# A change to a kernel

A Trainium2 kernel in raw Bass. Each change is traced through the code before it is run; then its result is given, and at the end why.

## The inputs

From the reference program:

~~~python
D_MODEL = 2048
BATCH = 1
SEQ = 256
DEPTH = 2
HEAD_DIM = 128
N_HEADS = D_MODEL // HEAD_DIM
H_DIFF = N_HEADS // 4
H_FOX = (N_HEADS - H_DIFF) // 2
H_DIL = N_HEADS - H_FOX - H_DIFF
DIFF_QK_DIM = HEAD_DIM // 2
DIFF_V_DIM = HEAD_DIM
DIL_PATTERNS = ((128, 1), (512, 4), (2048, 16))
Q_BLOCK = 128
NUM_BUCKETS = 32
MAX_DISTANCE = 2048
D_FF = 4 * D_MODEL
N_MOD = 6
RMS_EPS = 1e-6
FOX_QKV = 3 * H_FOX * HEAD_DIM
DIL_QKV = 3 * H_DIL * HEAD_DIM
DIFF_QK = 4 * H_DIFF * DIFF_QK_DIM
DIFF_V = H_DIFF * DIFF_V_DIM
P_IN = FOX_QKV + H_FOX + DIL_QKV + DIFF_QK + DIFF_V
SPLIT_IDX = [FOX_QKV, FOX_QKV + H_FOX, FOX_QKV + H_FOX + DIL_QKV, FOX_QKV + H_FOX + DIL_QKV + DIFF_QK]
kernel_name = "hybrid_fox_dilated_diff_adaln"
_drawn_inputs = setup_inputs
def setup_inputs(seed: int = 0) -> dict:
    key = jax.random.key(seed)
    ks = jax.random.split(key, 18)
    f32 = jnp.float32
    nrm = lambda k, shape, s: jax.random.normal(k, shape, f32) * s
    return {
        "x": nrm(ks[0], (BATCH, SEQ, D_MODEL), 1.0),
        "c": nrm(ks[1], (BATCH, D_MODEL), 1.0),
        "w_ada": nrm(ks[2], (DEPTH, D_MODEL, N_MOD * D_MODEL), 0.5 * D_MODEL ** -0.5),
        "b_ada": nrm(ks[3], (DEPTH, N_MOD * D_MODEL), 0.02),
        "norm1_g": 1.0 + nrm(ks[4], (DEPTH, D_MODEL), 0.05),
        "w_in": nrm(ks[5], (DEPTH, D_MODEL, P_IN), D_MODEL ** -0.5),
        "b_forget": 2.0 + nrm(ks[6], (DEPTH, H_FOX), 0.5),
        "lambda_q1": nrm(ks[7], (DEPTH, DIFF_QK_DIM), 0.1),
        "lambda_k1": nrm(ks[8], (DEPTH, DIFF_QK_DIM), 0.1),
        "lambda_q2": nrm(ks[9], (DEPTH, DIFF_QK_DIM), 0.1),
        "lambda_k2": nrm(ks[10], (DEPTH, DIFF_QK_DIM), 0.1),
        "diff_subln_g": 1.0 + nrm(ks[11], (DEPTH, DIFF_V_DIM), 0.05),
        "w_out": nrm(ks[12], (DEPTH, D_MODEL, D_MODEL), D_MODEL ** -0.5),
        "norm2_g": 1.0 + nrm(ks[13], (DEPTH, D_MODEL), 0.05),
        "w_mlp1": nrm(ks[14], (DEPTH, D_MODEL, D_FF), D_MODEL ** -0.5),
        "w_mlp2": nrm(ks[15], (DEPTH, D_FF, D_MODEL), D_FF ** -0.5),
        "rel_table": nrm(ks[16], (NUM_BUCKETS, H_DIL + H_DIFF), 0.5),
        "final_norm_g": 1.0 + nrm(ks[17], (D_MODEL,), 0.05),
    }
def setup_inputs(seed=0):
    import zlib
    import numpy as np
    out = dict(_drawn_inputs(seed))
    spreads = {}
    factors = {'lambda_q1': 3.587,
     'lambda_k1': 5.643,
     'lambda_q2': 8.0,
     'lambda_k2': 7.144,
     'diff_subln_g': 4.45}
    for name, (base, spread) in spreads.items():
        noise = np.random.default_rng([zlib.crc32(name.encode()), seed]).standard_normal(out[name].shape)
        drawn = base * np.exp(spread * noise) if base else spread * noise
        out[name] = __import__('jax').numpy.asarray(drawn.astype(out[name].dtype))
    for name, factor in factors.items():
        out[name] = (out[name] * factor).astype(out[name].dtype)
    return out
~~~

## The kernel

This version passes the check below. Parts that the changes do not touch are left out, as marked.

~~~python
from contextlib import ExitStack
import math
import numpy as np
import concourse.bass as bass
from concourse import mybir
F32 = mybir.dt.float32
F32R = mybir.dt.float32r
ALU = mybir.AluOpType
ACT = mybir.ActivationFunctionType
AX_X = mybir.AxisListType.X
P = 128
D = 2048
S = 256
DEPTH = 2
TB = S // P
KT = D // P
HD = 128
H_FOX, H_DIL, H_DIFF = 6, 6, 4
DQK = 64
# ... lines 20 to 23 left out
TOP = 3e38
NB = H_DIL + H_DIFF
NUM_BUCKETS, MAX_DISTANCE = 32, 2048
N = 512
CH = 8
RING = 4
GROUPS = 48
FF0 = 16
PART = 1024
PAIRS = 8
# ... lines 34 to 37 left out
PAIR_A, PAIR_B, PAIR_T = 0, 2, 4
NORM_BANKS = (4, 5, 2, 3, 6, 7, 4, 5)
B_T, B_Y, B_M = 4, 6, 7
# ... lines 41 to 48 stand in the diff
OUT_ORDER = ([(j, k) for j in (0, 1) for k in range(6)] + [(j, k) for j in (0, 1) for k in (6, 7)]
             + [(j, k) for j in (2, 3) for k in range(CH)])
# ... lines 51 to 76 left out
def trunk(nc, x, c, w_ada, b_ada, norm1_g, w_in, b_forget, lambda_q1, lambda_k1, lambda_q2, lambda_k2,
          diff_subln_g, w_out, norm2_g, w_mlp1, w_mlp2, rel_table, final_norm_g,
          hot, kinds, causal, tri, ident, flip, out):
    with ExitStack() as ctx:
# ... lines 81 to 83 left out
        def sem(name):
            return ctx.enter_context(nc.semaphore(name))
        x_res = sb("x_res", [P, TB, D])
        h_hi, h_lo = sb("h_hi", [P, KT, S], F32R), sb("h_lo", [P, KT, S], F32R)
        u_hi, u_lo = sb("u_hi", [P, KT, S], F32R), sb("u_lo", [P, KT, S], F32R)
        gate = sb("gate", [P, D])
# ... lines 90 to 93 left out
        area = sb("area", [P, 7168])
        bias = sb("bias", [P, NB, S])
        ident_sb, tri_sb = sb("ident_sb", [P, P]), sb("tri_sb", [P, P])
# ... lines 97 to 99 left out
        mods = sb("mods", [P, 2, 2, KT])
        gsc = sb("gsc", [P, KT])
# ... lines 102 to 111 left out
        ps = ctx.enter_context(nc.psum_tensor("ps", [P, 8, 512], F32))
# ... lines 113 to 115 left out
        f_row = area[:, 5376:5632]
        f_one = area[:, 4864:5376].rearrange("p (a n) -> p a n", a=2)
        pair_bias = f_one
# ... lines 119 to 125 stand in the diff
        squares = area[:, 1024:2560], area[:, 2560:3072]
        xn = area[:, 4096:6144].rearrange("p (b t n) -> p b t n", b=2, t=TB)
        h32 = area[:, 6144:7168].rearrange("p (b n) -> p b n", b=2)
# ... lines 129 to 140 left out
        w_used = sem("w_used")
# ... lines 142 to 145 left out
        mod_summed = sem("mod_summed")
        mod_out = sem("mod_out")
        out_act = sem("out_act")
        out_dve = sem("out_dve")
        gated_done = sem("gated_done")
        x_first = sem("x_first")
        sq_done = sem("sq_done")
        stat_sum, stat_ms, stat_rstd = sem("stat_sum"), sem("stat_ms"), sem("stat_rstd")
# ... lines 154 to 160 stand in the diff
        f_turned, f_tok, f_sums, f_copied, f_masked = (sem(k) for k in (
            "f_turned", "f_tok", "f_sums", "f_copied", "f_masked"))
        qk_turned, qk_copied = sem("qk_turned"), sem("qk_copied")
        scored, z_done, exp_done, rden_done, rlam_done, first_scaled, p_done = (sem(k) for k in (
            "scored", "z_done", "exp_done", "rden_done", "rlam_done", "first_scaled", "p_done"))
        p_turned, p_copied, y_done, y_hi, y_lo = (sem(k) for k in ("p_turned", "p_copied", "y_done", "y_hi", "y_lo"))
        ysq_done, yms_done, yrs_done, yn_done, yn_turned, y32_done = (sem(k) for k in (
# ... lines 168 to 174 stand in the diff
        bias_mm, dist_mm, dist_out, dist_saved, flipped_in, bias_out, lam_dot, lam_exp, lam_diff, lam_done = (sem(k) for k in (
            "bias_mm", "dist_mm", "dist_out", "dist_saved", "flipped_in", "bias_out", "lam_dot", "lam_exp", "lam_diff", "lam_done"))
        bias_taken, stood, stood_pool = sem("bias_taken"), sem("stood"), sem("stood_pool")
        y_final, s_out = sem("y_final"), sem("s_out")
        scratch = nc.dram_tensor("bias_by_distance", (NB, 383), F32).ap()
        blocks = bass.AP(tensor=scratch.tensor, offset=scratch.offset, ap=[[1, P], [383, NB], [1, S]])
        def tiles0(l):
# ... lines 182 to 190 stand in the diff
            def load_chunk(q, s, sources):
                sp.wait_ge(w_split, q + 1)
                for lo, width, src in sources:
                    sp.dma_start(w_raw[:, s, :, lo:lo + width], src).then_inc(w_landed[s], 32 // len(sources))
            def load_tile(layer, t, k, col):
                sp.wait_ge(a_done, t + 1)
                sp.dma_start(ada_raw[:, k % 4, :], w_ada[layer, k * P:(k + 1) * P, bass.ds(col, PART)])\
                  .then_inc(a_landed[k % 4], 16)
            def group(q, sources, before, tiles, loaded=0):
                for c in range(loaded, CH):
                    load_chunk(q + c, c % RING, sources(c))
                    counts, first, tile = before if c < 4 else tiles
                    at = c + 4 if c < 4 else c - 4
                    for n in range(first + sum(counts[:at]), first + sum(counts[:at + 1])):
                        tile(n)
# ... lines 206 to 246 left out
            for l in range(DEPTH):
# ... lines 248 to 251 left out
                t0 = tiles0(l)
# ... lines 253 to 266 left out
                group(chunk_no(l, 11), two(wi, COL_DIFF + 512 + S, COL_DIFF + 1024 + S), none, (TILES_11, 0, tile_c))
                tiles_c = TILES_11 + TILES_OUT
                for s, (j, k) in enumerate(OUT_ORDER):
# ... lines 270 to 290 stand in the diff
                t, j = n % TB, n // TB
                sp.wait_ge(y_final, n + 1)
                sp.dma_start(out[0, t * P:(t + 1) * P, N * j:N * j + N], x_res[:, t, N * j:N * j + N]).then_inc(s_out, 16)
            sp.wait_ge(s_out, 16 * 4 * TB)
        @block.gpsimd
        def _(pool):
            pool.sem_inc(w_split, RING)
            pool.sem_inc(w_used, RING)
# ... lines 299 to 305 left out
            def start_part(n, slot, free, layer, col):
                if free is not None:
                    pool.wait_ge(mod_summed, free)
                    pool.sem_inc(stood_pool, 1)
                pool.memset(ada_acc[:, slot, :], 0.0).then_inc(acc_zeroed, 1)
                pool.wait_ge(acc_zeroed, n + 1)
                pool.dma_start(ada_acc[0:1, slot, :], b_ada[layer:layer + 1, bass.ds(col, PART)]).then_inc(acc_bias[slot], 16)
# ... lines 313 to 319 left out
            for l in range(DEPTH):
                n0 = tiles0(l) // 16
# ... lines 322 to 327 left out
                with pool.Fori(0, 3) as i:
                    start_part(n0 + 1 + i, 1, n0 + 1 + i, l, 3 * D + PART * i)
                start_part(n0 + 4, 0, n0 + 3, l, 2 * D + PART)
                start_part(n0 + 5, 1, n0 + 4, l, 4 * D + PART)
# ... lines 332 to 345 stand in the diff
        def _(act):
            def round_chunk(q, s, turn):
                act.wait_ge(w_landed[s], 32 * turn)
                act.wait_ge(w_used, q + 1)
                act.activation(w_hi[:, s], w_raw[:, s], ACT.Copy).then_inc(w_rounded, 1)
            def group(l, g, side, take_out, last=False):
# ... lines 352 to 363 left out
            def mod_row(n, col):
                act.wait_ge(mod_summed, n + 1)
                act.activation(gate[:, bass.ds(col, N)], ps[:, B_Y, :], ACT.Copy)
                act.activation(gate[:, bass.ds(col + N, N)], ps[:, B_M, :], ACT.Copy).then_inc(mod_out, 1)
# ... lines 368 to 371 left out
            def qk_copy(pair, scale):
                act.wait_ge(qk_turned, pair + 1)
                act.activation(q_t, ps[:, B_T, :], ACT.Copy, scale=scale)
                act.activation(k_t, ps[:, B_T + 1, :], ACT.Copy).then_inc(qk_copied, 1)
            def exps(pair, maps):
                act.wait_ge(z_done, pair + 1)
                for m in range(maps):
                    for b in range(TB):
                        r = z[:, m, P * b:P + 2 * P * b]
                        last = act.activation(r, r, ACT.Exp, scale=-1.0, bias=low[:, 2 * m + b:2 * m + b + 1],
                                              accum_out=den[:, 2 * m + b:2 * m + b + 1])
                last.then_inc(exp_done, 1)
            def p_copy(pair):
                act.wait_ge(p_turned, pair + 1)
                act.activation(p_t[:, 0, :], ps[:, B_T, 0:384], ACT.Copy)
                act.activation(p_t[:, 1, :], ps[:, B_T + 1, 0:384], ACT.Copy).then_inc(p_copied, 1)
# ... lines 388 to 391 left out
            def y_squares(pair):
                act.wait_ge(y_done, pair + 1)
                for m in range(4):
                    last = act.activation(y32[:, m * P:(m + 1) * P], ps[:, B_Y, m * P:(m + 1) * P], ACT.Square,
                                          accum_out=yss[:, m:m + 1])
                last.then_inc(ysq_done, 1)
            def y_gain(l, n, k):
                act.wait_ge(yn_turned, n + 1)
                act.activation(y32, ps[:, B_M, :], ACT.Copy, scale=sub_col[:, l:l + 1]).then_inc(y32_done, 1)
                act.wait_ge(y32_done, n + 1)
                act.activation(u_hi[:, k:k + 2, :], y32.rearrange("p (a n) -> p a n", a=2), ACT.Copy).then_inc(y_hi, 1)
            def squares_ahead(n, groups):
                act.wait_ge(out_dve, groups)
                for t in range(TB):
                    if t:
                        act.wait_ge(sq_done, 4 * n + 1)
                    act.activation(squares[0], x_res[:, t, 0:3 * N], ACT.Square, accum_out=ssq[:, t, 0:1]).then_inc(sq_done, 1)
            def squares_rest(n, firsts, groups):
                for t in range(TB):
                    if t == 0:
                        act.wait_ge(x_first, firsts)
                    else:
                        act.wait_ge(out_dve, groups)
                    act.wait_ge(sq_done, 4 * n + 2 + t)
                    act.activation(squares[1], x_res[:, t, 3 * N:D], ACT.Square, accum_out=ssq[:, t, 1:2]).then_inc(sq_done, 1)
# ... lines 417 to 431 stand in the diff
            act.activation(cols[:], ps[:, B_T, 0:80], ACT.Copy).then_inc(cols_done, 1)
            act.wait_ge(lam_dot, 1)
# ... lines 434 to 445 left out
            for n in range(4):
                if n == 3:
                    for s in range(RING):
                        round_chunk(s, s, 1)
                mod_column(n, mods[:, 0, n // 2, 8 * (n % 2):8 * (n % 2) + 8])
# ... lines 451 to 458 stand in the diff
                    act.activation(wf_hi[:], wf_raw[:], ACT.Copy).then_inc(wf_rounded, 1)
                def log_forget():
# ... lines 461 to 463 left out
                    act.activation(fe, fa, ACT.Exp, scale=-1.0).then_inc(f_e, 1)
                    act.wait_ge(f_e, l + 1)
                    act.activation(fl, fe, ACT.Ln, bias=1.0).then_inc(f_l, 1)
# ... lines 467 to 474 left out
                with act.Fori(0, 3) as i:
# ... lines 476 to 478 left out
                    group(l, 3 * i + 2, mixer(2 * i + pair0, 2 * i), lambda: qkv_out(l, 3 * i + 2, 2, PAIR_B))
                    group(l, 3 * i + 3, mixer(2 * i + (pair0 + 1), 2 * i + H_FOX), lambda: qkv_out(l, 3 * i + 3, 0, PAIR_A))
                    mods2 = mods[:, 1].rearrange("p a k -> p (a k)")
# ... lines 482 to 500 stand in the diff
                    for j in range(8):
                        def squared():
                            for b in range(2):
                                u = 8 * f + (2 * (j - 1) + b)
                                act.wait_ge(relu_turned, u + 1)
                                act.wait_ge(u_split, u + 1)
                                act.activation(u32[:, b, :], ps[:, B_T + b, :], ACT.Square).then_inc(u32_done, 1)
                                act.wait_ge(u32_done, u + 1)
# ... lines 509 to 511 left out
                        def relu():
                            act.wait_ge(w_used, 8 * CH * i + (RING + chunk_no(l, FF0) + 8 * CH * first + CH * (j + 1)))
                            bank = PAIR_A if j % 2 == 0 else PAIR_B
# ... lines 515 to 538 stand in the diff
                dve.wait_ge(w_rounded, q + 1)
                dve.tensor_tensor(w_lo[:, s], w_raw[:, s], w_hi[:, s].bitcast(F32), ALU.subtract).then_inc(w_split, 1)
            def sum_tile(t, k, slot, parts):
                dve.wait_ge(a_landed[k % 4], 4 * t + 16 * (k // 4 + 1))
                if k == 0:
                    dve.wait_ge(acc_bias[slot], 16 * parts)
                dve.wait_ge(a_done, t + k + 4)
                dve.scalar_tensor_tensor(out=ada_acc[:, slot, :], in0=ada_raw[:, k % 4, :], scalar=cols[:, k:k + 1],
                                         in1=ada_acc[:, slot, :], op0=ALU.mult, op1=ALU.add).then_inc(a_done, 1)
            def group(l, g, counts, tile, side, take_out, last=False):
# ... lines 549 to 580 left out
            def diff_weights(l, pair, n):
# ... lines 582 to 592 left out
                for m in range(2):
                    for b in range(TB):
                        at = slice(P * b, P + 2 * P * b)
                        last = dve.scalar_tensor_tensor(out=z[:, m, at], in0=z[:, 2 + m, at],
# ... lines 597 to 603 left out
            def y_norm(n):
                dve.wait_ge(ysq_done, n + 1)
                dve.tensor_scalar(yms[:], yss[:], 1.0 / HD, EPS, ALU.mult, ALU.add).then_inc(yms_done, 1)
                dve.wait_ge(yrs_done, n + 1)
                for m in range(4):
                    last = dve.tensor_scalar(y32[:, m * P:(m + 1) * P], ps[:, B_Y, m * P:(m + 1) * P], yrs[:, m:m + 1],
                                             None, ALU.mult)
                last.then_inc(yn_done, 1)
            def y_split_diff(pair, k):
# ... lines 613 to 619 stand in the diff
                for t in range(TB):
# ... lines 621 to 627 stand in the diff
                dve.wait_ge(sq_done, 4 * n + 4)
                dve.tensor_tensor(ssum[:], ssq[:, :, 0], ssq[:, :, 1], ALU.add).then_inc(stat_sum, 1)
                dve.wait_ge(stat_sum, n + 1)
                dve.tensor_scalar(msq[:], ssum[:], 1.0 / D, EPS, ALU.mult, ALU.add).then_inc(stat_ms, 1)
            def scale_piece(n, s):
                if s == 0:
                    dve.wait_ge(stat_rstd, n + 1)
                if s >= 2:
                    dve.wait_ge(xt_done, 8 * n + 2 * s - 2)
                for t in range(TB):
                    last = dve.tensor_scalar(xn[:, s % 2, t, :], x_res[:, t, N * s:N * s + N], rstd[:, t:t + 1],
                                             None, ALU.mult)
                last.then_inc(xn_done, 1)
            def gain_scale(n, parts):
                dve.wait_ge(mod_out, parts)
                gain = cols[:, 16 + 32 * (n % 2) + KT * (n // 2):32 + 32 * (n % 2) + KT * (n // 2)]
# ... lines 644 to 650 stand in the diff
            def norm(n, parts):
                gain_scale(n, parts)
# ... lines 653 to 657 left out
            dve.wait_ge(s_lam, 16 * 4 * DEPTH)
            for a in range(2):
                for l in range(DEPTH):
                    last = dve.tensor_tensor_reduce(lam_junk[:, 2 * a + l], lam_sb[:, 2 * a, l], lam_sb[:, 2 * a + 1, l],
# ... lines 662 to 672 left out
            for t in range(START_TILES):
# ... lines 674 to 679 left out
                    scale_piece(0, 1)
                if t in range(54, 54 + RING):
# ... lines 682 to 688 stand in the diff
                else:
                    gain_scale(0, n0)
# ... lines 691 to 709 left out
                with dve.Fori(0, 3) as i:
                    def tile_b(first):
                        return lambda m: sum_tile(16 * i + (t0 + 16), first + m, 1, i + (in1 + 1))
                    def own_rows():
                        dve.wait_ge(f_copied, l + 1)
                        for a in range(2):
                            last = dve.tensor_scalar(f_one[0:H_FOX, a, :], f_row[0:H_FOX, :],
# ... lines 717 to 729 left out
                def tile_c(m):
                    if m < 16:
                        sum_tile(t0 + 64, m, 0, in0 + 2)
                    else:
# ... lines 734 to 764 stand in the diff
                                u, k = 8 * f + (2 * (j - 1) + b), 4 * (j - 1) + 2 * b
                                dve.wait_ge(u_rounded, u + 1)
# ... lines 767 to 806 stand in the diff
                else:
                    for i in range(2):
                        quarter(2, i)
            norm_stats(2 * DEPTH)
            dve.wait_ge(s_fin, 16)
            dve.wait_ge(stat_rstd, 2 * DEPTH + 1)
# ... lines 813 to 818 left out
        def _(pe):
# ... lines 820 to 829 left out
            def group(q, hi, lo, bank, side={}, ahead={}):
                for c in range(CH):
                    if c in ahead:
                        ahead[c]()
                    multiply(q + c, c % RING, c, hi, lo, bank, c == 0, c == CH - 1)
                    if c in side:
                        side[c]()
            def sum_columns(n, slot):
                pe.wait_ge(a_done, 16 * n + 20)
                if not (isinstance(n, int) and n == 0):
                    pe.wait_ge(mod_out, n)
                for m in range(8):
                    mm = pe.matmul(ps[:, B_M, m:m + 1], ada_acc[:, slot, m * P:(m + 1) * P], ones[:, 0:1], start=True, stop=True)
                mm.then_inc(mod_summed, 1)
            def sum_rows(n, slot):
                pe.wait_ge(a_done, 16 * n + 20)
                pe.wait_ge(mod_out, n)
                pe.matmul(ps[:, B_Y, :], ones[:, 0:P], ada_acc[:, slot, 0:N], start=True, stop=True)
                pe.matmul(ps[:, B_M, :], ones[:, 0:P], ada_acc[:, slot, N:2 * N], start=True, stop=True).then_inc(mod_summed, 1)
            def turn_piece(n, s, parts):
                pe.wait_ge(xn_done, 4 * n + s + 1)
# ... lines 851 to 857 stand in the diff
                            col = (2 * u + a) * P
                            mm = pe.transpose(ps[:, NORM_BANKS[2 * s + u], a * S + t * P:a * S + (t + 1) * P],
                                              xn[:, s % 2, t, col:col + P], ident_sb[:])
                    mm.then_inc(xt_done, 1)
            def need_h(n):
                return {c: (lambda c=c: pe.wait_ge(h_split, 8 * n + c + 1)) for c in range(CH)}
            def turn_qk(pair, outs, q, k):
                pe.wait_ge(out_act, outs)
                for b, (slot, col) in enumerate((q, k)):
                    for a in range(2):
                        for t in range(TB):
                            mm = pe.transpose(ps[:, B_T + b, a * S + t * P:a * S + (t + 1) * P],
# ... lines 870 to 900 left out
            def turn_p(pair):
                pe.wait_ge(p_done, pair + 1)
                for a in range(2):
                    for n in range(3):
                        mm = pe.transpose(ps[:, B_T + a, n * P:(n + 1) * P], z[:, a, n * P:(n + 1) * P], ident_sb[:])
                mm.then_inc(p_turned, 1)
# ... lines 907 to 922 left out
            def turn_y(n):
                pe.wait_ge(yn_done, n + 1)
                for m in range(4):
                    mm = pe.transpose(ps[:, B_M, m * P:(m + 1) * P], y32[:, m * P:(m + 1) * P], ident_sb[:])
                mm.then_inc(yn_turned, 1)
# ... lines 928 to 943 left out
            for l in range(DEPTH):
# ... lines 945 to 973 left out
                with pe.Fori(0, 3) as i:
# ... lines 975 to 987 left out
                    group(q + 2 * CH, h_hi, h_lo, PAIR_T, {6: shift_scale})
                pair = pair0 + 6
# ... lines 990 to 999 stand in the diff
                    bank = PAIR_A if j % 2 == 0 else PAIR_B
                    if k == 0:
                        if j < 2:
# ... lines 1003 to 1048 stand in the diff
    import concourse.bacc as bacc
    from concourse.bass_utils import run_bass_kernel_spmd
    nc = bacc.Bacc("TRN2", target_bir_lowering=False, num_devices=1)
# ... lines 1052 to 1059 left out
~~~

## The check

Each version is built for the chip and then run in the instruction-level simulator with its race detector on. The run must end, and the outputs must be finite and agree with the reference within bounds. A version can fail by a data race, a semaphore race, a deadlock, NaN or inf, wrong values, a read of memory that it has not written, or a refusal by the build. The simulator fills memory that was never written with NaN and refuses most reads of bytes that still belong to an earlier tile.

## Change 1, to the kernel above

~~~diff
--- before.py
+++ after.py
@@ -41,8 +41,9 @@
 TILES_0, TILES_1 = [1] * 8, [2] * 4 + [0] * 4
 TILES_B = [[1] * 6 + [0] * 2, [1] * 6 + [0] * 2, [1] * 4 + [0] * 4]
 TILES_11 = [1] * 6 + [0] * 2
-TILES_OUT = [1] * 10 + [0] * 6 + [1] * 8 + [2] * 4 + [0] * 4
-TILES_GATE2, TILES_NEXT = [1, 0, 1, 0] + [0] * 4, [1] * 4 + [0] * 4
+TILES_OUT = [1] * 10 + [0] * 2 + [1] * 16 + [0] * 4
+TILES_GATE2 = [[1] * 6 + [0] * 2, [1] * 5 + [0] * 3, [1] * 5 + [0] * 3] * 2 + [[0] * 8] * 2
+TILES_NEXT = [1] * 4 + [0] * 4
 START_TILES = 64
 OWN_TILES = 128
 PARTS = (START_TILES + OWN_TILES) // 16 * DEPTH
@@ -119,7 +120,6 @@
         p_t = area[:, 5632:6400].rearrange("p (a n) -> p a n", a=2)
         y32 = area[:, 6400:6912]
         fx, fa, fe, fl, fm, lf = (area[0:H_FOX, 3072 + S * n:3072 + S * (n + 1)] for n in range(6))
-        mlp_acc = area[:, 0:4096].rearrange("p (t n) -> p t n", t=TB)
         u_tok = area[:, 4096:5120].rearrange("p (t n) -> p t n", t=TB)
         u32 = area[:, 5120:6144].rearrange("p (b n) -> p b n", b=2)
         gated = area[:, 0:1024].rearrange("p (t n) -> p t n", t=TB)
@@ -154,7 +154,8 @@
         gsc_done = sem("gsc_done")
         xn_done = sem("xn_done")
         xt_done = sem("xt_done")
-        h32_done, h_rounded, h_split = sem("h32_done"), sem("h_rounded"), sem("h_split")
+        h_even, h_odd = sem("h_even"), sem("h_odd")
+        h_rounded, h_split = sem("h_rounded"), sem("h_split")
         wf_landed, wf_rounded, wf_split = sem("wf_landed"), sem("wf_rounded"), sem("wf_split")
         f_logits, f_x, f_a, f_e, f_l, f_min, f_log = (sem(k) for k in (
             "f_logits", "f_x", "f_a", "f_e", "f_l", "f_min", "f_log"))
@@ -168,7 +169,6 @@
             "ysq_done", "yms_done", "yrs_done", "yn_done", "yn_turned", "y32_done"))
         relu_done, relu_turned, u32_done, u_rounded, u_split = (sem(k) for k in (
             "relu_done", "relu_turned", "u32_done", "u_rounded", "u_split"))
-        acc_clear, acc_gated, acc_added = sem("acc_clear"), sem("acc_gated"), sem("acc_added")
         s_const, s_rows, s_x, s_lam, s_small, s_fin = (sem(k) for k in (
             "s_const", "s_rows", "s_x", "s_lam", "s_small", "s_fin"))
         fill_done, rows_turned, cols_done = sem("fill_done"), sem("rows_turned"), sem("cols_done")
@@ -182,9 +182,7 @@
             return START_TILES + l * (OWN_TILES + START_TILES)
         def chunk_no(l, g):
             return CH * (GROUPS * l + g)
-        W_IN_GROUPS, DVE_GROUPS, GATED_GROUPS = 12, 20, 12
-        def dve_before(l, f):
-            return DVE_GROUPS * l + 4 + 4 * f
+        W_IN_GROUPS, GATED = 12, 20
         block = ctx.enter_context(nc.Block())
         @block.sync
         def _(sp):
@@ -270,21 +268,21 @@
                     load_chunk(chunk_no(l, 12) + s, s % RING, [(0, N, wo[:, 2 * k:2 * k + 2, N * j:N * j + N])])
                     for n in range(sum(tiles_c[:s + 4]), sum(tiles_c[:s + 5])):
                         tile_c(n)
-                for first in (0, 2):
-                    counts = TILES_NEXT if first else TILES_GATE2
-                    counts = [0] * 8 if first and l == DEPTH - 1 else counts
-                    with sp.Fori(0, 2) as i:
-                        def tile_e(n):
-                            if first:
-                                load_tile(l + 1, t0 + OWN_TILES + 32 * i + n, n % 16, D * i + PART * (n // 16))
-                            else:
-                                load_tile(l, t0 + 96 + 16 * i + n, n, 5 * D + PART * i)
-                        for j in range(8):
-                            if j < 4:
-                                src = lambda c: [(0, N, w1[:, 2 * c:2 * c + 2, bass.ds(D * i + (D * first + N * j), N)])]
-                            else:
-                                src = lambda c: [(0, N, w2[:, bass.ds(KT * i + (KT * first + 2 * c), 2), N * (j - 4):N * (j - 3)])]
-                            group(chunk_no(l, FF0) + 8 * CH * (first + i) + CH * j, src, none, (counts, sum(counts) * j, tile_e))
+                def quarter(f, before, counts, tile):
+                    for j in range(8):
+                        if j < 4:
+                            src = lambda c: [(0, N, w1[:, 2 * c:2 * c + 2, bass.ds(D * f + N * j, N)])]
+                        else:
+                            src = lambda c: [(0, N, w2[:, bass.ds(KT * f + 2 * c, 2), N * (j - 4):N * (j - 3)])]
+                        group(chunk_no(l, FF0) + 8 * CH * f + CH * j, src,
+                              (counts[j - 1], sum(map(sum, counts[:j - 1])), tile) if j else before,
+                              (counts[j], sum(map(sum, counts[:j])), tile))
+                quarter(0, none, TILES_GATE2,
+                        lambda n: load_tile(l, t0 + 96 + n, n % 16, 5 * D + PART * (n // 16)))
+                quarter(1, none, [none[0]] * 8, None)
+                with sp.Fori(0, 2) as i:
+                    quarter(i + 2, none, [TILES_NEXT if l < DEPTH - 1 else none[0]] * 8,
+                            lambda n: load_tile(l + 1, t0 + OWN_TILES + 32 * i + n, n % 16, D * i + PART * (n // 16)))
             sp.wait_ge(mod_summed, PARTS)
             sp.dma_start(final_g, final_norm_g.rearrange("(a n) -> a n", a=1).to_broadcast([P, D])).then_inc(s_fin, 16)
             for n in range(4 * TB):
@@ -332,14 +330,12 @@
                 for a in range(2):
                     pool.wait_ge(yms_done, 2 * l + a + 1)
                     pool.tensor_tensor(yrs[:], yms[:], half_neg[:], ALU.pow).then_inc(yrs_done, 1)
+                start_part(n0 + 6, 0, n0 + 5, l, 5 * D)
+                start_part(n0 + 7, 1, n0 + 6, l, 5 * D + PART)
                 inv_rms(2 * l + 1)
-                pool.wait_ge(h_split, 8 * (2 * l + 2))
-                pool.memset(mlp_acc, 0.0).then_inc(acc_clear, 1)
-                with pool.Fori(0, 2) as i:
-                    start_part(n0 + 6 + i, 0, n0 + 6 + i, l, 5 * D + PART * i)
                 if l < DEPTH - 1:
                     with pool.Fori(0, 2) as i:
-                        start_part(n0 + 8 + 2 * i, 0, n0 + 8 + 2 * i, l + 1, D * i)
+                        start_part(n0 + 8 + 2 * i, 0, n0 + 7 + 2 * i, l + 1, D * i)
                         start_part(n0 + 9 + 2 * i, 1, n0 + 8 + 2 * i, l + 1, D * i + PART)
             inv_rms(2 * DEPTH)
         @block.scalar
@@ -417,15 +413,18 @@
             def build_h(n):
                 act.wait_ge(gsc_done, n + 1)
                 for u in range(8):
-                    act.wait_ge(xt_done, 8 * n + u + 1)
-                    if u >= 2:
-                        act.wait_ge(h_split, 8 * n + u - 1)
-                    for a in range(2):
-                        k = 2 * u + a
-                        last = act.activation(h32[:, u % 2, a * S:(a + 1) * S], ps[:, NORM_BANKS[u], a * S:(a + 1) * S],
-                                              ACT.Identity, scale=gsc[:, k:k + 1], bias=mods[:, n % 2, 0, k:k + 1])
-                    last.then_inc(h32_done, 1)
-                    act.wait_ge(h32_done, 8 * n + u + 1)
+                    if u % 2 == 0:
+                        act.wait_ge(xt_done, 8 * n + u + 1)
+                        if u >= 2:
+                            act.wait_ge(h_split, 8 * n + u - 1)
+                        for a in range(2):
+                            k = 2 * u + a
+                            last = act.activation(h32[:, 0, a * S:(a + 1) * S], ps[:, NORM_BANKS[u], a * S:(a + 1) * S],
+                                                  ACT.Identity, scale=gsc[:, k:k + 1], bias=mods[:, n % 2, 0, k:k + 1])
+                        last.then_inc(h_even, 1)
+                        act.wait_ge(h_even, 4 * n + u // 2 + 1)
+                    else:
+                        act.wait_ge(h_odd, 4 * n + u // 2 + 1)
                     act.activation(h_hi[:, 2 * u:2 * u + 2, :], h32[:, u % 2, :].rearrange("p (a n) -> p a n", a=2),
                                    ACT.Copy).then_inc(h_rounded, 1)
             act.wait_ge(rows_turned, 1)
@@ -451,8 +450,8 @@
             for l in range(DEPTH):
                 n0, pair0, last_layer = tiles0(l) // 16, PAIRS * l, l == DEPTH - 1
                 if l:
-                    squares_ahead(2 * l, DVE_GROUPS * l - 1)
-                    squares_rest(2 * l, GATED_GROUPS * l, DVE_GROUPS * l)
+                    squares_ahead(2 * l, GATED * l - 1)
+                    squares_rest(2 * l, GATED * l, GATED * l)
                 build_h(2 * l)
                 def round_forget():
                     act.wait_ge(wf_landed, 16 * (l + 1))
@@ -482,19 +481,20 @@
                     group(l, 3 * i + 4, {5: lambda: mod_column(i + (n0 + 1), mods2[:, bass.ds(8 * i, 8)])},
                           lambda: qkv_out(l, 3 * i + 4, 1, PAIR_T))
                 pair = pair0 + 6
-                group(l, 11, {0: lambda: qk_copy(pair, DQK ** -0.5), 1: lambda: exps(pair, 4), 3: lambda: p_copy(pair),
-                              4: lambda: y_squares(pair), 6: lambda: y_gain(l, 2 * l, 12)},
+                group(l, 11, {0: lambda: qk_copy(pair, DQK ** -0.5), 2: lambda: exps(pair, 4), 5: lambda: p_copy(pair),
+                              6: lambda: y_squares(pair)},
                       lambda: qkv_out(l, 11, 2, PAIR_B))
                 pair = pair0 + 7
-                side = {0: lambda: qk_copy(pair, DQK ** -0.5), 2: lambda: exps(pair, 4), 5: lambda: p_copy(pair),
-                        6: lambda: y_squares(pair), 8: lambda: y_gain(l, 2 * l + 1, 14), 12: lambda: mod_row(n0 + 4, PART),
-                        27: lambda: squares_ahead(2 * l + 1, DVE_GROUPS * l + 3),
+                side = {0: lambda: y_gain(l, 2 * l, 12), 1: lambda: qk_copy(pair, DQK ** -0.5), 4: lambda: exps(pair, 4),
+                        7: lambda: p_copy(pair), 8: lambda: y_squares(pair), 10: lambda: y_gain(l, 2 * l + 1, 14),
+                        12: lambda: mod_row(n0 + 4, PART),
+                        27: lambda: squares_ahead(2 * l + 1, GATED * l + 3),
                         29: lambda: mod_column(n0 + 5, mods2[:, 24:32])}
                 for s in range(32):
                     q = chunk_no(l, 12) + 4 + s
                     round_chunk(q, s % RING, q // RING + 1)
                     side.get(s, lambda: None)()
-                squares_rest(2 * l + 1, GATED_GROUPS * l + 4, DVE_GROUPS * l + 4)
+                squares_rest(2 * l + 1, GATED * l + 4, GATED * l + 4)
                 build_h(2 * l + 1)
                 def quarter(first, i):
                     f = i + (4 * l + first)
@@ -515,24 +515,24 @@
                             act.activation(u_tok[:, 0, :], ps[:, bank, :], ACT.Relu)
                             act.activation(u_tok[:, 1, :], ps[:, bank + 1, :], ACT.Relu).then_inc(relu_done, 1)
                         side = {1: squared} if 1 <= j <= 4 else {}
-                        if j == 7 and not first:
-                            side[5] = lambda: mod_row(i + (n0 + 6), PART * i)
-                        if first and not last_layer and j in (4, 7):
+                        if j in (3, 6) and first == 0:
+                            side[1 if j == 6 else 2] = lambda: mod_row(n0 + 5 + j // 3, PART * (j // 6))
+                        if first == 2 and not last_layer and j in (4, 7):
                             a = j // 7
                             mods1 = mods[:, 0].rearrange("p a k -> p (a k)")
                             side[5 * a] = lambda: mod_column(2 * i + (n0 + 8 + a), mods1[:, bass.ds(16 * i + 8 * a, 8)])
                         group(l, 8 * i + (FF0 + 8 * first + j), side, relu if j < 4 else lambda: None,
                               last=last_layer and first == 2 and j == 7 and isinstance(i, int) and i == 1)
-                with act.Fori(0, 2) as i:
-                    quarter(0, i)
+                quarter(0, 0)
+                quarter(1, 0)
                 if not last_layer:
                     with act.Fori(0, 2) as i:
                         quarter(2, i)
                 else:
                     for i in range(2):
                         quarter(2, i)
-            squares_ahead(2 * DEPTH, DVE_GROUPS * DEPTH - 1)
-            squares_rest(2 * DEPTH, GATED_GROUPS * DEPTH, DVE_GROUPS * DEPTH)
+            squares_ahead(2 * DEPTH, GATED * DEPTH - 1)
+            squares_rest(2 * DEPTH, GATED * DEPTH, GATED * DEPTH)
         @block.vector
         def _(dve):
             def split_chunk(q, s):
@@ -613,7 +613,7 @@
                 dve.wait_ge(y_hi, pair + 1)
                 dve.tensor_tensor(u_lo[:, k:k + 2, :], y32.rearrange("p (a n) -> p a n", a=2),
                                   u_hi[:, k:k + 2, :].bitcast(F32), ALU.subtract).then_inc(y_lo, 1)
-            def add_gated(d, gated_before, used, bank, col):
+            def add_gated(d, used, bank, col):
                 dve.wait_ge(w_used, RING + used)
                 if not (isinstance(d, int) and d == 0):
                     dve.wait_ge(out_dve, d)
@@ -621,7 +621,7 @@
                     dve.tensor_tensor(gated[:, t, :], ps[:, bank + t, :], gate[:, col:col + N], ALU.mult)\
                        .then_inc(gated_done, 1)
                 for t in range(TB):
-                    dve.wait_ge(gated_done, 2 * gated_before + t + 1)
+                    dve.wait_ge(gated_done, 2 * d + (t + 1))
                     dve.tensor_tensor(x_res[:, t, col:col + N], x_res[:, t, col:col + N], gated[:, t, :], ALU.add)\
                        .then_inc((x_first, out_dve)[t], 1)
             def norm_stats(n):
@@ -644,7 +644,18 @@
                 dve.scalar_tensor_tensor(out=gsc[:], in0=mods[:, n % 2, 1, :], scalar=1.0, in1=gain,
                                          op0=ALU.add, op1=ALU.mult).then_inc(gsc_done, 1)
             def lows(n, s):
-                for u in (2 * s, 2 * s + 1):
+                o = 2 * s + 1
+                if s == 0:
+                    dve.wait_ge(gsc_done, n + 1)
+                dve.wait_ge(xt_done, 8 * n + o + 1)
+                if s:
+                    dve.wait_ge(h_split, 8 * n + 2 * s)
+                for a in range(2):
+                    k = 2 * o + a
+                    last = dve.tensor_scalar(h32[:, 1, a * S:(a + 1) * S], ps[:, NORM_BANKS[o], a * S:(a + 1) * S],
+                                             gsc[:, k:k + 1], mods[:, n % 2, 0, k:k + 1], ALU.mult, ALU.add)
+                last.then_inc(h_odd, 1)
+                for u in (2 * s, o):
                     dve.wait_ge(h_rounded, 8 * n + u + 1)
                     dve.tensor_tensor(h_lo[:, 2 * u:2 * u + 2, :], h32[:, u % 2, :].rearrange("p (a n) -> p a n", a=2),
                                       h_hi[:, 2 * u:2 * u + 2, :].bitcast(F32), ALU.subtract).then_inc(h_split, 1)
@@ -682,7 +693,7 @@
                     split_chunk(t - 54, t - 54)
             for l in range(DEPTH):
                 t0, n0, pair0, last_layer = tiles0(l), tiles0(l) // 16, PAIRS * l, l == DEPTH - 1
-                in0, in1 = 2 + 6 * l, 2 + 6 * l
+                in0, in1 = 2 + 5 * l, 2 + 7 * l
                 nothing = lambda: None
                 if l:
                     norm(2 * l, n0)
@@ -734,31 +745,33 @@
                         sum_tile(t0 + 80, m - 16, 1, in1 + 4)
                 pair = pair0 + 6
                 group(l, 11, TILES_11, tile_c,
-                      {1: lambda: (logits(pair, "diff", H_DIL, 4), diff_weights(l, pair, 2 * l)), 4: lambda: y_norm(2 * l),
-                       6: lambda: y_split_diff(pair, 12)}, nothing)
+                      {1: lambda: logits(pair, "diff", H_DIL, 4), 2: lambda: diff_weights(l, pair, 2 * l),
+                       6: lambda: y_norm(2 * l)}, nothing)
                 pair = pair0 + 7
-                d0, x0, q0 = DVE_GROUPS * l, GATED_GROUPS * l, chunk_no(l, 12)
-                side = {2: lambda: (logits(pair, "diff", H_DIL + 2, 4), diff_weights(l, pair, 2 * l + 1)),
-                        6: lambda: y_norm(2 * l + 1), 8: lambda: y_split_diff(pair, 14)}
+                d0, q0 = GATED * l, chunk_no(l, 12)
+                side = {0: lambda: y_split_diff(pair0 + 6, 12), 3: lambda: logits(pair, "diff", H_DIL + 2, 4),
+                        4: lambda: diff_weights(l, pair, 2 * l + 1), 8: lambda: y_norm(2 * l + 1),
+                        10: lambda: y_split_diff(pair, 14)}
                 m = sum(TILES_11)
                 for s in range(32):
-                    if s == 15:
+                    if s == 14:
                         dve.wait_ge(mod_out, n0 + 1)
-                        add_gated(d0, x0, q0 + 14, PAIR_A, 0)
-                        add_gated(d0 + 1, x0 + 1, q0 + 16, PAIR_B, N)
-                    if s == 23:
+                        add_gated(d0, q0 + 14, PAIR_A, 0)
+                    if s == 16:
+                        add_gated(d0 + 1, q0 + 16, PAIR_B, N)
+                    if s == 24:
                         dve.wait_ge(mod_out, n0 + 5)
-                        add_gated(d0 + 2, x0 + 2, q0 + 24, PAIR_A, 2 * N)
+                        add_gated(d0 + 2, q0 + 24, PAIR_A, 2 * N)
                     if s == 31:
-                        add_gated(d0 + 3, x0 + 3, q0 + 32, PAIR_B, 3 * N)
+                        add_gated(d0 + 3, q0 + 32, PAIR_B, 3 * N)
                     split_chunk(q0 + 4 + s, s % RING)
                     for _ in range(TILES_OUT[s]):
                         tile_c(m)
                         m += 1
                     side.get(s, nothing)()
                 norm(2 * l + 1, n0 + 6)
-                def quarter(first, i):
-                    f = i + (4 * l + first)
+                def quarter(f0, i):
+                    f = i + (4 * l + f0)
                     for j in range(8):
                         def split_hidden():
                             for b in range(2):
@@ -767,40 +780,27 @@
                                 dve.tensor_tensor(u_lo[:, k:k + 2, :], u32[:, b, :].rearrange("p (a n) -> p a n", a=2),
                                                   u_hi[:, k:k + 2, :].bitcast(F32), ALU.subtract).then_inc(u_split, 1)
                         def add_up():
-                            d = 4 * i + (DVE_GROUPS * l + 4 + 4 * first + j - 4)
-                            used = 8 * CH * i + (chunk_no(l, FF0) + 8 * CH * first + CH * (j + 1))
-                            bank, col = (PAIR_A if j % 2 == 0 else PAIR_B), N * (j - 4)
-                            if first:
-                                add_gated(d, 4 * i + (GATED_GROUPS * l + j), used, bank, col)
-                                return
-                            dve.wait_ge(w_used, RING + used)
-                            dve.wait_ge(acc_clear, l + 1)
-                            dve.wait_ge(out_dve, d)
-                            for t in range(TB):
-                                last = dve.tensor_tensor(mlp_acc[:, t, col:col + N], ps[:, bank + t, :],
-                                                         mlp_acc[:, t, col:col + N], ALU.add)
-                            last.then_inc(out_dve, 1)
-                        if first:
-                            counts = TILES_NEXT if not last_layer else [0] * 8
+                            if j in (4, 6) and f0 == 0:
+                                dve.wait_ge(mod_out, n0 + 5 + j // 2)
+                            add_gated(4 * i + (GATED * l + 4 * f0 + j),
+                                      8 * CH * i + (chunk_no(l, FF0) + 8 * CH * f0 + CH * (j + 1)),
+                                      PAIR_A if j % 2 == 0 else PAIR_B, N * (j - 4))
+                        if f0 == 0:
+                            counts, first = TILES_GATE2[j], sum(map(sum, TILES_GATE2[:j]))
+                            tile = lambda m: sum_tile(t0 + 96 + 16 * (first + m >= 16), (first + m) % 16,
+                                                      int(first + m >= 16), (in1 + 5 if first + m >= 16 else in0 + 3))
+                        elif f0 == 2 and not last_layer:
+                            counts = TILES_NEXT
                             slot, k0 = j // 4, 4 * (j % 4)
                             tile = lambda m: sum_tile(32 * i + (t0 + OWN_TILES + 16 * slot), k0 + m, slot,
-                                                              i + ((in0, in1)[slot] + 5))
+                                                              i + (in0 + 4, in1 + 6)[slot])
                         else:
-                            counts = TILES_GATE2
-                            tile = lambda m: sum_tile(16 * i + (t0 + 96), 2 * j + m, 0, i + (in0 + 3))
-                        group(l, 8 * i + (FF0 + 8 * first + j), counts, tile,
+                            counts, tile = [0] * 8, None
+                        group(l, 8 * i + (FF0 + 8 * f0 + j), counts, tile,
                               {1: split_hidden} if 1 <= j <= 4 else {}, add_up if j >= 4 else nothing,
-                              last=last_layer and first == 2 and j == 7 and isinstance(i, int) and i == 1)
-                with dve.Fori(0, 2) as i:
-                    quarter(0, i)
-                dve.wait_ge(mod_out, n0 + 8)
-                dve.wait_ge(out_dve, dve_before(l, 2))
-                for t in range(TB):
-                    dve.tensor_tensor(mlp_acc[:, t, :], mlp_acc[:, t, :], gate[:], ALU.mult).then_inc(acc_gated, 1)
-                for t in range(TB):
-                    dve.wait_ge(acc_gated, TB * l + t + 1)
-                    dve.tensor_tensor(x_res[:, t, :], x_res[:, t, :], mlp_acc[:, t, :], ALU.add).then_inc(acc_added, 1)
-                dve.wait_ge(acc_added, TB * (l + 1))
+                              last=last_layer and f0 == 2 and j == 7 and isinstance(i, int) and i == 1)
+                quarter(0, 0)
+                quarter(1, 0)
                 if not last_layer:
                     with dve.Fori(0, 2) as i:
                         quarter(2, i)
@@ -851,7 +851,8 @@
                 if s == 2:
                     pe.wait_ge(mod_out, parts)
                 if s == 3:
-                    pe.wait_ge(h32_done, 8 * n + 2)
+                    pe.wait_ge(h_even, 4 * n + 1)
+                    pe.wait_ge(h_odd, 4 * n + 1)
                 for u in range(2):
                     for a in range(2):
                         for t in range(TB):
@@ -990,10 +991,11 @@
                 pe.wait_ge(out_act, outs + 9)
                 group(chunk_no(l, 11), h_hi, h_lo, PAIR_B, {
                     1: lambda: turn_qk(pair, outs + 11, (0, 0), (0, S)), 2: lambda: score_diff(pair, n0 + 4),
-                    4: lambda: turn_p(pair), 5: lambda: mix_diff(pair, 1, S), 7: lambda: turn_y(2 * l)})
+                    6: lambda: turn_p(pair), 7: lambda: mix_diff(pair, 1, S)})
                 pair = pair0 + 7
-                side = {1: lambda: turn_qk(pair, outs + 12, (1, 0), (2, 0)), 3: lambda: score_diff(pair, n0 + 4),
-                        6: lambda: turn_p(pair), 7: lambda: mix_diff(pair, 2, S), 9: lambda: turn_y(2 * l + 1),
+                side = {1: lambda: turn_y(2 * l), 2: lambda: turn_qk(pair, outs + 12, (1, 0), (2, 0)),
+                        4: lambda: score_diff(pair, n0 + 4), 8: lambda: turn_p(pair), 9: lambda: mix_diff(pair, 2, S),
+                        11: lambda: turn_y(2 * l + 1),
                         13: lambda: (pe.wait_ge(y_lo, pair + 2), sum_rows(n0 + 4, 0)),
                         30: lambda: sum_columns(n0 + 5, 1)}
                 for s, (j, k) in enumerate(OUT_ORDER):
@@ -1003,46 +1005,49 @@
                             pe.wait_ge(out_act, outs + (10 if j == 0 else 12))
                             pe.wait_ge(y_lo, pair0 + 7)
                         else:
-                            pe.wait_ge(out_dve, DVE_GROUPS * l + j - 1)
+                            pe.wait_ge(out_dve, GATED * l + j - 1)
                     if j < 2 and k >= 6:
                         pe.wait_ge(y_lo, pair0 + k + 2)
                     multiply(chunk_no(l, 12) + s, s % RING, k, u_hi, u_lo, bank, k == 0, k == CH - 1)
                     side.get(s, lambda: None)()
                 for s in range(4):
                     turn_piece(2 * l + 1, s, n0 + 6)
-                for first in (0, 2):
-                    with pe.Fori(0, 2) as i:
-                        f = i + (4 * l + first)
-                        before = 4 * i + (DVE_GROUPS * l + 4 + 4 * first)
-                        for j in range(8):
-                            def turn_hidden():
-                                u = 8 * f + 2 * (j - 1)
-                                pe.wait_ge(relu_done, 4 * f + j)
-                                if j > 1:
-                                    pe.wait_ge(u32_done, u)
-                                for b in range(2):
-                                    for a in range(2):
-                                        for t in range(TB):
-                                            col = (2 * b + a) * P
-                                            mm = pe.transpose(ps[:, B_T + b, a * S + t * P:a * S + (t + 1) * P],
-                                                              u_tok[:, t, col:col + P], ident_sb[:])
-                                    mm.then_inc(relu_turned, 1)
-                            ahead, side = need_h(2 * l + 1) if j == 0 and not first else {}, {}
-                            if j in (0, 1):
-                                pe.wait_ge(out_dve, before + j - 1)
-                            if j in (6, 7):
-                                pe.wait_ge(out_dve, before + j - 5)
-                            if 1 <= j <= 4:
-                                side[2] = turn_hidden
-                            if j == 4:
-                                ahead = {0: lambda: pe.wait_ge(u_split, 8 * f + 8), 6: lambda: pe.wait_ge(u_split, 8 * f + 9),
-                                         7: lambda: pe.wait_ge(u_split, 8 * f + 10)}
-                            if first and l < DEPTH - 1 and j in (4, 7):
-                                side[1 + 5 * (j // 7)] = lambda: sum_columns(2 * i + (n0 + 8 + j // 7), j // 7)
-                            if not first and j == 7:
-                                side[6] = lambda: sum_rows(i + (n0 + 6), 0)
-                            group(8 * CH * i + (chunk_no(l, FF0) + 8 * CH * first + CH * j),
-                                  *((h_hi, h_lo) if j < 4 else (u_hi, u_lo)), PAIR_A if j % 2 == 0 else PAIR_B, side, ahead)
+                def quarter(first, i):
+                    f = i + (4 * l + first)
+                    before = 4 * i + (GATED * l + 4 + 4 * first)
+                    for j in range(8):
+                        def turn_hidden():
+                            u = 8 * f + 2 * (j - 1)
+                            pe.wait_ge(relu_done, 4 * f + j)
+                            if j > 1:
+                                pe.wait_ge(u32_done, u)
+                            for b in range(2):
+                                for a in range(2):
+                                    for t in range(TB):
+                                        col = (2 * b + a) * P
+                                        mm = pe.transpose(ps[:, B_T + b, a * S + t * P:a * S + (t + 1) * P],
+                                                          u_tok[:, t, col:col + P], ident_sb[:])
+                                mm.then_inc(relu_turned, 1)
+                        ahead, side = need_h(2 * l + 1) if j == 0 and first == 0 else {}, {}
+                        if j in (0, 1):
+                            pe.wait_ge(out_dve, before + j - 1)
+                        if j in (6, 7):
+                            pe.wait_ge(out_dve, before + j - 5)
+                        if 1 <= j <= 4:
+                            side[2] = turn_hidden
+                        if j == 4:
+                            ahead = {0: lambda: pe.wait_ge(u_split, 8 * f + 8), 6: lambda: pe.wait_ge(u_split, 8 * f + 9),
+                                     7: lambda: pe.wait_ge(u_split, 8 * f + 10)}
+                        if first == 2 and l < DEPTH - 1 and j in (4, 7):
+                            side[1 + 5 * (j // 7)] = lambda: sum_columns(2 * i + (n0 + 8 + j // 7), j // 7)
+                        if first == 0 and j in (3, 6):
+                            side[1] = lambda: sum_rows(n0 + 5 + j // 3, j // 6)
+                        group(8 * CH * i + (chunk_no(l, FF0) + 8 * CH * first + CH * j),
+                              *((h_hi, h_lo) if j < 4 else (u_hi, u_lo)), PAIR_A if j % 2 == 0 else PAIR_B, side, ahead)
+                quarter(0, 0)
+                quarter(1, 0)
+                with pe.Fori(0, 2) as i:
+                    quarter(2, i)
 _INS = ["x", "c", "w_ada", "b_ada", "norm1_g", "w_in", "b_forget", "lambda_q1", "lambda_k1", "lambda_q2", "lambda_k2",
         "diff_subln_g", "w_out", "norm2_g", "w_mlp1", "w_mlp2", "rel_table", "final_norm_g"]
 def kernel(**inputs):
~~~

### Trace

1. Hunks in order.
- `TILES_OUT`, `TILES_GATE2`: a new spread of adaLN tiles over weight chunks.
- `mlp_acc` (area 0:4096) and `acc_clear/acc_gated/acc_added` go; `h32_done` splits into `h_even`, `h_odd`.
- `GATED = 20` replaces two counters.
- SP: `quarter(0)`, `quarter(1)` unrolled, and a Fori over 2 and 3.
- Pool: parts n0+6 and n0+7 start in slots 0 and 1, before `inv_rms(2l+1)`.
- ACT: `build_h` keeps the even pieces; the diff-pair sides and `mod_row` move.
- DVE: `add_gated` counts by `d`; `lows` builds the odd pieces; `in0`, `in1` change; quarters 0 and 1 add straight into `x_res`.
- PE: turn_piece waits, moved sides, `sum_rows` at j=3 and j=6.

2. Tile counts. `TILES_OUT` sums to 10+16=26, plus 6 in `TILES_11`: 32, two parts. SP after out chunk s loads `tiles_c[s+4]`, that is `TILES_OUT[s-4]`; DVE step s-4 splits that same chunk and then takes those tiles. At s=31 SP reaches `TILES_OUT[27]`; the four left are zeros. `TILES_GATE2` rows sum to 6,5,5,6,5,5,0,0: 16 by j=2, 32 by j=5. SP at j=1, c=0 takes entry 4 of row 0 from `first`=0: tile 4. At j=3, c=4 `first`=16 gives tile 16, slot 0 of the raw ring, column 5*D+PART. The last row is zeros, so `before=none` in quarter 1 loses nothing.

3. Do the slot counts match? Four start parts give 2 per slot, as in the existing constants. Per layer, slot 0 takes n0, n0+4, n0+6, n0+8, n0+10 and slot 1 takes n0+1..3, n0+5, n0+7, n0+9, n0+11 (the n0 start is in omitted lines, but the counts imply it). That is 5 and 7: `in0, in1 = 2 + 5 * l, 2 + 7 * l`. Part n0+6 waits `in0 + 3`, n0+7 waits `in1 + 5`, next-layer parts wait `i + (in0 + 4, in1 + 6)[slot]`. All equal the true load counts.

4. Is a slot zeroed too early? n0+6 follows n0+4 and waits `mod_summed` n0+5; n0+7 follows n0+5 and waits n0+6. In the Fori, slot 0 with i=0 follows n0+6 and waits n0+7; with i=1 it follows n0+8 and waits n0+9. Slot 1 waits n0+8 and n0+10, after n0+7 and n0+9. Each is the reader's completion. `inv_rms` now stands behind `mod_summed` n0+6, from PE at out step 30; that needs tiles finished at DVE step 27 and `mod_out` n0+5 from ACT step 12, neither of which needs `inv_rms`.

5. Group 11 for a cycle. ACT rounds chunk c+4 once PE has used chunk c. PE turns q/k at 1 and scores at 2; DVE logits at 1 lead to ACT exps at 2, then DVE weights at 2. PE step 6 needs chunk 6, split at DVE step 2 before `diff_weights`. ACT `p_copy` at 5 waits PE 6; PE 7 needs DVE step 3 for its chunk and that `p_copy` for `mix_diff`; ACT squares at 6, DVE norm at 6. Every producer is reachable.

6. Out steps. PE at s=0 has `pe.wait_ge(y_lo, pair0 + 7)`, while pair 6 is now split at DVE side 0 behind PE's `turn_y` at s=1. Deadlock? The same block waits `y_lo` `pair0 + k + 2` for k=6 and `pair + 2` before `sum_rows`; in layer 1 the latter is 17, with 16 splits in all. The passing code therefore carries an offset of one, its line omitted, and pair0+7 means pairs up to 5. So s=0 passes. PE 1 turns y, ACT 0 gains, DVE 0 splits. Pair 7: PE 2, ACT 1, PE 4, DVE 3, ACT 4, DVE 4, PE 8, ACT 7, PE 9, ACT 8, DVE 8, PE 11, ACT 10, DVE 10. PE s=12 wants pair 6, s=13 wants pair 7: both ready.

7. Does pair 7's `y_squares` overwrite `y32` before DVE's split of pair 6 reads it? It waits `y_done`, which follows `p_done` from DVE step 4, behind that split in DVE order. `score_diff`, whose banks are omitted, follows `qk_copied`, itself behind `y_gain`'s read of `B_M`; `turn_y`'s wait covers DVE's read of `B_Y`.

8. Gated adds. Group j=0 finishes at s=13 (q0+14), j=1 at s=15 (q0+16). DVE takes them at s=14 and 16; PE's j=2 wait of `out_dve` +1 and j=3 wait of +2 precede neither producer's needs. In step 24 `add_gated` waits PE 23, whose chunk was split at DVE 19; step 31 waits PE 31, split at 27.

9. `d` in the MLP: j=4 of quarter 0 gives 20l+4, quarter 3 j=7 gives 20l+19. Each add increments `gated_done` twice, `x_first` and `out_dve` once, so `2 * d + (t+1)`, `GATED * l + 4` and `GATED * l - 1` are right. PE `before + j - 1` at j=0 covers the previous user of PAIR_A (j=6 of the preceding quarter), and j=1 that of PAIR_B; j=6 waits the j=4 add. The removed accumulator waits guarded only bytes that are gone.

10. Is `gate` ready? PE sums n0+6 at j=3, c=1 (tiles finished in j=2) and n0+7 at j=6, c=1 (tiles finished in j=5). ACT writes columns 0:1024 and 1024:2048, raising `mod_out` to n0+7 and n0+8; DVE waits exactly these at j=4 and j=6. Attention's readers of gate ended before `squares_rest` passed `GATED * l + 4`. ACT's `squared` at j=3, c=1 waits PE `turn_hidden` at c=2, whose chunk was rounded earlier.

11. The h pieces. DVE writes `h32[:, 1]` from banks 5, 3, 7, 5; ACT reads 4, 2, 6, 4. No bank is shared at once, as the PSUM page of the Trainium skill demands for engines in one bank and quadrant. PE's fourth piece reuses 4 and 5 after `h_even` and `h_odd` ≥ 4n+1. DVE's next odd write waits `h_split` 8n+2s, which implies ACT's rounding of the previous odd piece and DVE's own read. ACT's `u>=2` write waits the matching even split.

12. Operands: one PSUM tensor and two `[P,1]` scalars, both fp32, which the VectorE page allows. `gsc` is covered by `gsc_done`, a same-engine read that needs that wait; `mods` by `gain_scale`'s `mod_out`. The calls of `lows` in `norm` are omitted: `scale_piece(n, 3)` needs only `xt_done` 8n+4, so calls after all the pieces, or interleaved, both let PE's s=3 proceed. `h32[:, 1]` overlaps `y32`, whose readers ended before xt_done.

13. No fault appears in the printed lines. The riskiest access is DVE's write of `h32[:, 1]` beside ACT's rounding, closed by `dve.wait_ge(h_split, 8 * n + 2 * s)`. Remaining doubt lies in omitted aliases and in `norm`'s call order. The forecast is a pass.

Verdict before the run: it passes the check (chance of passing: 87 in 100).

### Result

The version passed the check.

## Why change 1 passed

A near version deadlocked:

~~~text
DeadlockException: Deadlock detected!
simulate(): machine quiescent with 6 timeline(s) still parked — deadlock:
  Core 0: DVE waits for SP, SP waits for DVE.
  The program has branches, so an instruction said to be still to come may never run.
  Core 0: DVE is stuck at I-8048 (EventSemaphore, just before kernel.py:546): a_landed1 (Sem108) is 624 and must be >= 640. SP I-1010 (DMACopy, kernel.py:195) would add 16, but comes 1 instruction after I-1008, where SP is stuck; 42 more instructions would add to it.
[cut]
~~~

From that version to this one:

~~~diff
--- before.py
+++ after.py
@@ -42,7 +42,7 @@
 TILES_B = [[1] * 6 + [0] * 2, [1] * 6 + [0] * 2, [1] * 4 + [0] * 4]
 TILES_11 = [1] * 6 + [0] * 2
-TILES_OUT = [1] * 10 + [0] * 5 + [1, 1] + [1] * 11 + [2, 1] + [0] * 2
+TILES_OUT = [1] * 10 + [0] * 2 + [1] * 16 + [0] * 4
 TILES_GATE2 = [[1] * 6 + [0] * 2, [1] * 5 + [0] * 3, [1] * 5 + [0] * 3] * 2 + [[0] * 8] * 2
-TILES_NEXT = [1, 0] * 4
+TILES_NEXT = [1] * 4 + [0] * 4
 START_TILES = 64
 OWN_TILES = 128
~~~

The easiest place to break is the agreement between SP, which loads the adaLN tiles, and DVE, which consumes them. In the out-projection loop SP uses `tiles_c[s + 4]`, and `TILES_11` has 8 entries. At s=31 the loop therefore ends with `TILES_OUT[27]`. The next call, `quarter(0, none, ...)`, loads nothing for its first four chunks, so entries 28 to 31 are never loaded. DVE walks all 32 entries. `TILES_OUT = [1] * 10 + [0] * 2 + [1] * 16 + [0] * 4` keeps the last four at zero.

The near version had `[2, 1]` at entries 28 and 29, so tiles 29, 30 and 31 of `tile_c` were never loaded. DVE's wait for 640 on `a_landed1` is 4 * 144 + 16 * 4: tile 13 of part `t0 + 80` in layer 0, which is tile 29. The 624 is the count of that part's tile 9. SP had gone on to the gate tiles. Taking the offset of 4 in `a_done, t + k + 4`, `a_done` stood at 161; the load of tile 161, which would add to `a_landed1` and is likely I-1010, waits for 162. SP is stuck one instruction earlier, at I-1008: likely the weight chunk loaded before that tile (j=0, c=5), whose `sp.wait_ge(w_split, q + 1)` needs the split that DVE makes at s=29, while DVE stands at s=28 on the missing tile.

`[1, 0] * 4` in `TILES_NEXT` has the same flaw at entries 4 and 6 of j=7 (not run). The rule comes from the code.

On a chip. No chip run of this version is shown, and a pass in the simulator leaves that open.

The trace in hindsight. The forecast was right. Step 2 decided it: "At s=31 SP reaches `TILES_OUT[27]`; the four left are zeros" is exactly the protection the near version lost. It did not test the tail of `TILES_NEXT` at j=7.

Step 9 is false in "guarded only bytes that are gone": `acc_added` also ordered the adds into `x_res`, which remain and are now ordered by `add_gated`'s wait on `out_dve`.

Step 6's offset in `y_lo`, step 5's order inside the groups and step 12's calls of `lows` rested on left-out lines; the run that ended with correct values settles them in the simulator.

To carry over. When one queue loads tiles ahead of the queue that consumes them, and the counts are redistributed over chunks, check that each nonzero count at the end of a stage is reached by the loader's shifted index or passed to the next stage's opening chunks.
